# Transformer layer: gated feed-forwards, top-k masked attention, pooling mixer, two halves

A Trainium2 kernel in Tile, and a series of changes to it. Each change is traced through the code, then its result is given.

The kernel runs a feed-forward, a mixer and a second feed-forward over 1024 tokens in two halves of 512, splitting most fp32 matmul operands into a high and a low part for the tensor engine. SBUF and PSUM tiles come from pools by tag; `BUFS` and `PBUFS` give the slots, and the four PSUM tags "fg", "pv", "ba" and "bt" take 3, 1, 2 and 2 banks. The work is written as generators whose yields are charges, and `fill` draws steps of `other` until their charges cover those of `main`, which fixes the code order. The scheduler derives data order from the accesses, gives slots of one tag in code order, and `tc.issue_after` adds order among instructions of one engine. Intermediate operands pass between phases through DRAM tiles such as `p_dr`, `k_dr`, `q_dr` and `m_dr`.

## The inputs

The reference program's inputs, by name, type and shape:

~~~text
x: float32 [1, 1024, 1024]
ffn1_norm: float32 [1, 1024]
ffn1_w_gate: float32 [1, 1024, 2816]
ffn1_w_up: float32 [1, 1024, 2816]
ffn1_w_down: float32 [1, 2816, 1024]
mix_norm: float32 [1, 1024]
w_in: float32 [1, 1024, 2372]
q_norm: float32 [1, 64]
k_norm: float32 [1, 64]
pool_w: float32 [1, 4, 128, 128]
pool_scale: float32 [1, 512]
w_out: float32 [1, 1024, 1024]
ffn2_norm: float32 [1, 1024]
ffn2_w_gate: float32 [1, 1024, 2816]
ffn2_w_up: float32 [1, 1024, 2816]
ffn2_w_down: float32 [1, 2816, 1024]
~~~

## The kernel

This version passes the check below. Parts that the changes do not touch are left out, as marked.

~~~python
from contextlib import ExitStack, nullcontext
import numpy as np
import concourse.bass as bass
import concourse.tile as tile
from concourse import mybir
from concourse.masks import make_identity
from concourse._compat import with_exitstack
F32 = mybir.dt.float32
F32R = mybir.dt.float32r
BF16 = mybir.dt.bfloat16
I32 = mybir.dt.int32
AF = mybir.ActivationFunctionType
ALU = mybir.AluOpType
AX = mybir.AxisListType
S = 1024
D = 1024
DFF = 2816
HALF = 512
NK = D // 128
NF = DFF // 128
NH = 8
HD = 64
NEG = -1e30
DIAG = -1e38
TOPK = 256
EPS = 1e-6
C_Q, C_K, C_V, C_I, C_U = 0, 512, 1024, 1536, 1860
N_I = 324
HIGH = 10_000_000
NPIECE = 56
@with_exitstack
def hybrid_layer(ctx: ExitStack, tc: tile.TileContext, x, ffn1_norm, ffn1_w_gate, ffn1_w_up,
# ... lines 33 to 35 left out
    sb = ctx.enter_context(tc.tile_pool(name="sb", bufs=1))
    pp = ctx.enter_context(tc.tile_pool(name="pp", bufs=1, space=bass.MemoryType.PSUM))
    dr = ctx.enter_context(tc.tile_pool(name="dr", bufs=1, space=bass.MemoryType.DRAM))
    BUFS = {"XA": 4, "XB": 4, "x8": 4, "w": 5, "qm": 2, "a": 4, "bw": 3, "R": 4, "sc": 4, "mk": 6, "t": 2,
            "st": 4, "sel": 1, "sm": 3, "st2": 1}
    PBUFS = {"fg": 3, "pv": 1, "ba": 2, "bt": 2}
    uid = [0]
    def t(tag, shape, dt=F32, role=None):
        uid[0] += 1
        return sb.tile(shape, dt, name=f"{role or tag}{uid[0]}", tag=tag, bufs=BUFS.get(tag, 1))
    def bank(tag, role=None):
        uid[0] += 1
        return pp.tile([128, 512], F32, name=f"{role or tag}{uid[0]}", tag=tag, bufs=PBUFS[tag])
    def f(ap):
        return ap.bitcast(F32)
# ... lines 51 to 53 left out
    def mm(o, lhs, rhs, start, stop, goes_on=False):
        last_pe[0] = nc.tensor.matmul(o, lhs, rhs, start=start, stop=stop, skip_group_check=goes_on).ins
    def turn(o, src):
        last_pe[0] = nc.tensor.transpose(o, src, ident).ins
    def mm3(o, lh, ll, rh, rl, start, stop):
        mm(o, lh, rh, start, False)
        mm(o, lh, rl, False, False)
        mm(o, ll, rh, False, stop)
    ident = sb.tile([128, 128], F32, name="ident")
    make_identity(nc, ident)
    diag = sb.tile([128, 128], F32, name="diag")
    gains = sb.tile([128, 3, NK], F32, name="gains")
    pscale = sb.tile([128, 4], F32, name="pscale")
    gqk = sb.tile([128, 2, 2, HD], F32, name="gqk")
    ki = sb.tile([128, S], F32R, name="ki")
    wi = sb.tile([128, 8, 4], F32, name="wi")
    halo = sb.tile([128, 4, 16], F32, name="halo")
    mhalf = sb.tile([128, 8], F32, name="mhalf")
    nc.vector.memset(mhalf, -0.5)
    nc.vector.memset(halo, 0.0)
    q_dr = [dr.tile([4, 2, 128, 2, 256], F32, name=f"q_dr{h}") for h in range(2)]
    qi_dr = [[dr.tile([4, HD, 2, 128], F32, name=f"qi_dr{h}_{i}") for i in range(4)] for h in range(2)]
    k_dr = dr.tile([4, 128, 2, S], F32, name="k_dr")
    v_dr = dr.tile([S, NH, 2, HD], F32, name="v_dr")
    m_dr = [dr.tile([NK, 128, 2, HALF], F32, name=f"m_dr{h}") for h in range(2)]
    x_dr = [dr.tile([HALF, D], F32, name=f"x_dr{h}") for h in range(2)]
    a_dr = dr.tile([NF, 128, S], F32, name="a_dr")
    p_dr = [dr.tile([128, 2, 512], F32, name=f"p_dr{i}") for i in range(NPIECE)]
    xs = [None, None]
    def new_x(h):
        xs[h] = [t("x8", [128, 2, D]) for _ in range(2)]
    def x_at(h, i):
        return xs[h][i // 2][:, i % 2]
    def load_x(h, n=2):
        new_x(h)
        for i in range(0, 4, n):
            r0 = h * HALF + i * 128
            nc.sync.dma_start(xs[h][i // 2][:, i % 2:i % 2 + n],
                              x[0, r0:r0 + n * 128].rearrange("(i p) c -> p i c", p=128))
    def park_x(h):
        for i in range(2):
            nc.sync.dma_start(x_dr[h][i * 256:(i + 1) * 256].rearrange("(i p) c -> p i c", p=128), xs[h][i])
    def fetch_x(h):
        new_x(h)
        for i in range(2):
            nc.sync.dma_start(xs[h][i], x_dr[h][i * 256:(i + 1) * 256].rearrange("(i p) c -> p i c", p=128))
    def bcast(ap, n):
        return bass.AP(tensor=ap.tensor, offset=ap.offset, ap=[[0, 128], [1, n]])
    def load_gains():
        for i, g in enumerate((ffn1_norm, mix_norm, ffn2_norm)):
            nc.sync.dma_start(gains[:, i], g[0].rearrange("(k p) -> p k", p=128))
    def load_consts():
        nc.sync.dma_start(diag, c_diag)
        nc.sync.dma_start(pscale, pool_scale[0].rearrange("(g p) -> p g", p=128))
        for i, g in enumerate((q_norm, k_norm)):
            nc.sync.dma_start(gqk[:, i, 0], bcast(g, HD))
            nc.sync.dma_start(gqk[:, i, 1, :32], bcast(g[0, 32:], 32))
            nc.sync.dma_start(gqk[:, i, 1, 32:], bcast(g[0, :32], 32))
    def rstd_of(ss, n, width):
        r = t("st", [128, 8])
        nc.gpsimd.tensor_scalar(r[:, :n], ss, 1.0 / width, EPS, op0=ALU.mult, op1=ALU.add)
        nc.gpsimd.tensor_tensor(r[:, :n], r[:, :n], mhalf[:, :n], op=ALU.pow)
        return r
    def normed(h, i, tag="sc"):
        xi = t(tag, [128, D])
        junk = t("mk", [128, D], BF16)
        ss = t("st", [128, 8])
        nc.scalar.activation(junk, x_at(h, i), AF.Square, accum_out=ss[:, :1])
        r = rstd_of(ss[:, :1], 1, D)
        nc.vector.tensor_scalar(xi, x_at(h, i), r[:, :1], None, op0=ALU.mult)
        return xi
    def wanted(own, want):
        return want
    def normed_in_place(h, i):
        xi = x_at(h, i)
        junk = t("mk", [128, D], BF16)
        ss = t("st", [128, 8])
        nc.scalar.activation(junk, xi, AF.Square, accum_out=ss[:, :1])
        r = rstd_of(ss[:, :1], 1, D)
        nc.vector.tensor_scalar(xi, xi, r[:, :1], None, op0=ALU.mult)
        return xi
    def norm_transposed(h, which, region, home="sc", tags=("ba", "bt"), says=wanted):
        hT = [t("X" + region, [128, 4, HALF], F32R) for j in range(4)]
        xn = []
        for i in range(4):
            xn.append(normed(h, i, home))
            yield says(0.0, 2.5)
        for k in range(NK):
            ps = bank(tags[k % 2])
            for i in range(4):
                turn(ps[:, i * 128:(i + 1) * 128], xn[i][:, k * 128:(k + 1) * 128])
            hi, lo = hT[k // 4][:, k % 4], hT[2 + k // 4][:, k % 4]
            g = gains[:, which, k:k + 1]
            nc.scalar.activation(hi, ps, AF.Copy, scale=g)
            nc.vector.scalar_tensor_tensor(lo, ps, g, f(hi), op0=ALU.mult, op1=ALU.subtract)
            yield says(0.45, 0.8)
        return [hT[k // 4][:, k % 4] for k in range(NK)], [hT[2 + k // 4][:, k % 4] for k in range(NK)]
    def split(hi, lo, src, eng):
        nc.scalar.copy(hi, src)
        eng.tensor_sub(lo, src, f(hi))
    def rows(ap, n0, n1, c0, c1):
        return ap[0, n0 * 128:n1 * 128, c0:c1].rearrange("(k p) c -> p k c", p=128)
    def mixer_pieces():
        for which in range(3):
            for k in range(NK):
                yield rows(w_in, k, k + 1, (C_Q, C_K, C_V)[which], (C_Q, C_K, C_V)[which] + 512)
        for k in range(NK):
            yield rows(w_in, k, k + 1, C_I, C_I + N_I)
        for g in range(4):
            for kk in range(2):
                yield rows(w_in, 4 * kk, 4 * kk + 4, C_U + g * 128, C_U + (g + 1) * 128)
        for k in range(NK):
            for c in range(2):
                yield rows(w_out, k, k + 1, c * 512, (c + 1) * 512)
    P_QKV, P_I, P_U, P_O = 0, 24, 32, 40
    pieces = enumerate(mixer_pieces())
    def make_piece():
        i, src = next(pieces, (None, None))
        if src is None:
            return
        a, b = src.shape[1:]
        raw = t("mk", [128, 512], role="praw")
        nc.sync.dma_start(raw[:, :a * b].rearrange("p (a b) -> p a b", a=a), src)
        part = [t("mk", [128, 512], F32R, "p") for _ in range(2)]
        with tc.high_priority(offset=HIGH):
            split(part[0][:, :a * b], part[1][:, :a * b], raw[:, :a * b], nc.gpsimd)
        for l in range(2):
            nc.sync.dma_start(p_dr[i][:, l, :a * b], f(part[l][:, :a * b]))
    def get_piece(i, n=512, tag="bw"):
        w = t(tag, [128, 2, 512], F32R, "bw")
        last_sp[0] = nc.sync.dma_start(f(w[:, :, :n]), p_dr[i][:, :, :n]).ins
        return w[:, :, :n]
    def norm_blocks(which):
        small = iter(["R"] * 4 + ["bw"] * 3 + ["a"] * 4 + ["sc"])
        def operand(p):
            if p in "1267":
                x = t("XA" if p in "12" else "XB", [128, 4, HALF], F32R, "B")
                return [x[:, k] for k in range(4)]
            x = [t(next(small), [128, 2, HALF], F32R, "B") for _ in range(2)]
            return [x[k // 2][:, k % 2] for k in range(4)]
        B = {p: (operand(p), operand(p)) for p in "1267543"}
        def turned(h, k):
            ps = bank("bt" if k % 2 else "ba")
            for i in range(4):
                turn(ps[:, i * 128:(i + 1) * 128], xn[i][:, k * 128:(k + 1) * 128])
            return ps, gains[:, which, k:k + 1]
        xn = [normed_in_place(0, i) for i in range(4)]
        for k in range(NK):
            ps, g = turned(0, k)
            hi, lo = (b[k % 4] for b in B["12"[k // 4]])
            nc.scalar.activation(hi, ps, AF.Copy, scale=g)
            nc.vector.scalar_tensor_tensor(lo, ps, g, f(hi), op0=ALU.mult, op1=ALU.subtract)
        yield B
        xn = [normed_in_place(1, i) for i in range(4)]
        b22, t1 = ([t(tag, [128, 2, 512], role=role) for _ in range(2)] for tag, role in (("qm", "b22"), ("w", "t1")))
        b22, t1 = ([x[k // 2][:, k % 2] for k in range(4)] for x in (b22, t1))
        t3 = []
        for k in range(4):
            ps, g = turned(1, 4 + k)
            nc.scalar.activation(b22[k], ps, AF.Copy, scale=g)
            ps, g = turned(1, k)
            nc.vector.scalar_tensor_tensor(t1[k], ps, g, f(B["1"][0][k]), op0=ALU.mult, op1=ALU.subtract)
            t3.append(t("mk", [128, 512], role="t3"))
            nc.vector.scalar_tensor_tensor(t3[k], ps, g, b22[k], op0=ALU.mult, op1=ALU.subtract)
# ... lines 218 to 233 left out
    def first_blocks(W, tags):
        out = {}
        for p, k in (("1", 0), ("2", 4)):
            raw = t("t", [128, 4, 128], role="raw0")
            nc.sync.dma_start(raw, rows(W, k, k + 4, 0, 128))
            out[p] = t(tags[k // 4], [128, 2, 4, 128], F32R, "w0")
            with tc.high_priority(offset=HIGH):
                split(out[p][:, 0], out[p][:, 1], raw, nc.vector)
        return out
# ... lines 243 to 260 left out
    def product(o, w, b, first):
        for k in range(4):
            mm(o, w[:, 0, k], b[0][k], first and k == 0, False, not first)
            mm(o, w[:, 0, k], b[1][k], False, False, not first)
            mm(o, w[:, 1, k], b[0][k], False, k == 3, not first)
# ... lines 266 to 277 left out
        def finish(c, src):
            if gate:
                nc.scalar.activation(g[c], src, AF.Silu)
            else:
                nc.vector.scalar_tensor_tensor(g[c], src, 0.5, g[c], op0=ALU.mult, op1=ALU.mult)
                ff, col = 2 * j + int(c[0]) - 1, (int(c[1]) - 1) * HALF
                nc.sync.dma_start(a_out[ff, :, col:col + HALF], g[c])
        def c22():
            nc.vector.tensor_add(u3, u3, b[3])
            finish("22", u3)
        def add21():
            nc.vector.tensor_add(c21, u2, b[2])
            finish("21", c21)
        def add12():
            nc.vector.tensor_add(u2, u2, b[3])
            finish("12", u2)
# ... lines 294 to 300 left out
        def step(p, w, B):
            n = home[p]
            first = n not in b
            if first:
                b[n] = bank(tags[n])
            product(b[n], w[p], B[p], first)
            done.add(p)
            with tc.high_priority(offset=HIGH):
                for need, name, act in rules:
                    if name not in done and done.issuperset(need if isinstance(need, tuple) else (need,)):
                        act()
                        done.add(name)
        return step
    def expand(which, wg, wu, a_out, each=None):
# ... lines 315 to 320 left out
        B = next(stages)
# ... lines 322 to 346 left out
    GROUPS = [range(k, min(k + 4, NF)) for k in range(0, NF, 4)]
    subs = [(nc.vector,)]
    nsplit = [0]
    def split_shared(hi, lo, src):
        nsplit[0] += 1
        with tc.high_priority(offset=HIGH):
            split(hi, lo, src, subs[0][nsplit[0] % len(subs[0])])
    def down_weights(wd, gr, c):
        wts = []
        for k in range(gr[0], gr[-1] + 1, 2):
            raw = t("R", [128, 2, 512], role="rawd")
            last_raw[0] = nc.sync.dma_start(raw, rows(wd, k, k + 2, c * 512, (c + 1) * 512)).ins
            for j in range(2):
                w = t("w", [128, 2, 512], F32R, "wd")
                split_shared(w[:, 0], w[:, 1], raw[:, j])
                wts.append(w)
        return wts
    def down_group(h, gr, acts, wd, scale, done=None):
        n = len(gr)
        for c in range(2):
            cols = slice(c * 512, (c + 1) * 512)
            wts = down_weights(wd, gr, c)
            for i in range(4):
# ... lines 370 to 374 left out
                with tc.high_priority(offset=HIGH):
                    if scale == 1.0:
                        nc.vector.tensor_add(xo, ps, xo)
                    else:
                        nc.vector.scalar_tensor_tensor(xo, ps, scale, xo, op0=ALU.mult, op1=ALU.add)
                if done is not None and gr[-1] == NF - 1:
                    r0 = h * HALF + i * 128
                    nc.sync.dma_start(done[0, r0:r0 + 128, cols], xo)
                yield 0.68 * n
    def down(h, a_in, wd):
        for gr in GROUPS:
            n = len(gr)
            raw = t("XB", [128, 4, 512], role="rawa")
            nc.sync.dma_start(raw[:, :n], a_in[gr[0]:gr[0] + n, :, h * HALF:(h + 1) * HALF].rearrange("k p c -> p k c"))
            acts = []
            for j in range(n):
                a = t("a", [128, 2, 512], F32R)
                split_shared(a[:, 0], a[:, 1], raw[:, j])
                acts.append(a)
            yield from down_group(h, gr, acts, wd, 1.0)
    def ffn(h, hT, wg, wu, wd, done):
        hi, lo = hT
        def expand2(ff, W):
            wts = []
            for k0 in range(0, NK, 4):
                raw = t("R", [128, 4, 256], role="rawe")
                last_raw[0] = nc.sync.dma_start(raw, rows(W, k0, k0 + 4, ff * 128, (ff + 2) * 128)).ins
                wts.append(raw)
            for e in range(2):
                ps = bank("fg")
                for k0 in range(0, NK, 4):
                    w = t("w", [128, 2, 4, 128], F32R)
                    split_shared(w[:, 0], w[:, 1], wts[k0 // 4][:, :, e * 128:(e + 1) * 128])
                    for k in range(4):
                        mm3(ps, w[:, 0, k], w[:, 1, k], hi[k0 + k], lo[k0 + k], k0 + k == 0, k0 + k == NK - 1)
                yield ps
        pend = None
        for gr in GROUPS:
            acts = []
            for ff in range(gr[0], gr[-1] + 1, 2):
                s2 = []
                for pg in expand2(ff, wg):
                    s = t("t", [128, 512], role="silu")
                    with tc.high_priority(offset=HIGH):
                        nc.scalar.activation(s, pg, AF.Silu)
                    s2.append(s)
                    yield 5.4
                if pend is not None:
                    yield from down_group(*pend)
                    pend = None
                for s, pu in zip(s2, expand2(ff, wu)):
                    a = t("a", [128, 2, 512], F32R)
                    with tc.high_priority(offset=HIGH):
                        nc.vector.tensor_mul(s, s, pu)
                        nc.scalar.copy(a[:, 0], s)
                        subs[0][-1].tensor_sub(a[:, 1], s, f(a[:, 0]))
                    acts.append(a)
                    yield 5.4
            pend = (h, gr, acts, wd, 0.5, done)
        yield from down_group(*pend)
    def out_proj(h, region, last):
        mt = {}
        for k in (4, 5, 6, 7, 0, 1, 2):
            if k % 2 == 0:
                pair = t("X" + region, [128, 2, 2, HALF], F32R)
                n = 1 if k == 2 else 2
                nc.gpsimd.dma_start(pair[:, :n].rearrange("p k l c -> p k (l c)"),
                                    m_dr[h][k:k + n].rearrange("k p l c -> p k (l c)"))
            mt[k] = [pair[:, k % 2, l] for l in range(2)]
        mt[3] = last
        for c in range(2):
            banks = [bank(tag, "op") for tag in ("ba", "ba", "bt", "bt" if h else "pv")]
            for n, k in enumerate((4, 5, 6, 7, 0, 1, 2, 3)):
                with tc.issue_after(last_raw[0]) if c == 0 and n >= 3 else nullcontext():
                    wt = get_piece(P_O + 2 * k + c, tag="bw" if h else "sc")
                hi, lo = mt[k]
                for i in range(4):
                    tok = slice(i * 128, (i + 1) * 128)
                    mm3(banks[i], hi[:, tok], lo[:, tok], wt[:, 0], wt[:, 1], n == 0, n == NK - 1)
                if c == 0 and n == 5:
                    with tc.issue_after(last_sp[0]):
                        fetch_x(h)
                yield 0.0 if h else 1.0
            for i in range(4):
                xo = x_at(h, i)[:, c * 512:(c + 1) * 512]
                nc.vector.tensor_add(xo, banks[i], xo)
            yield 1.0
    def proj(hT, first, n, says, want, tags=("ba", "ba", "bt", "bt")):
        hi, lo = hT
        banks = [bank(tag, "pj") for tag in tags]
        for k in range(NK):
            wt = get_piece(first + k, n)
            for i, b in enumerate(banks):
                tok = slice(i * 128, (i + 1) * 128)
                mm3(b[:, :n], hi[k][:, tok], lo[k][:, tok], wt[:, 0], wt[:, 1], k == 0, k == NK - 1)
            yield says(12 * n * 0.00045, want)
        return banks
    def rope_tables(h):
        cs = t("mk", [128, 4, 2, HD])
        nc.sync.dma_start(cs, c_rope[h])
        return cs
    def index_proj(h, hT, cs, says, home, tags):
        banks = yield from proj(hT, P_I, N_I, says, 0.0, tags)
        for i in range(4):
            g = 4 * h + i
            s = t(home, [128, D], role="ix")
            nc.scalar.copy(s[:, 512:512 + N_I], banks[i][:, :N_I])
            r = s[:, 512:832].rearrange("p (h d) -> p h d", d=HD)
            o = s[:, 0:320].rearrange("p (h d) -> p h d", d=HD)
            m = t("mk", [128, 512])[:, :160].rearrange("p (h d) -> p h d", d=32)
            sh = [128, 5, 2, 16]
            cv = cs[:, i, 0].rearrange("p (a b two) -> p a b two", a=2, two=2)[:, :, :, 0]
            cv = cv[:, None].to_broadcast(sh)
            ns = cs[:, i, 1].rearrange("p (a b two) -> p a b two", a=2, two=2)[:, :, :, 0]
            nc.vector.tensor_mul(o[:, :, 0:32].rearrange("p h (a b) -> p h a b", a=2),
                                 r[:, :, 0:32].rearrange("p h (a b) -> p h a b", a=2), cv)
            nc.vector.tensor_mul(m[:, :, 0:16], r[:, :, 16:32], ns[:, 0:1].to_broadcast([128, 5, 16]))
            nc.vector.tensor_mul(m[:, :, 16:32], r[:, :, 0:16], ns[:, 1:2].to_broadcast([128, 5, 16]))
            nc.vector.tensor_add(o[:, :, 0:32], o[:, :, 0:32], m)
            nc.scalar.copy(o[:, :, 32:64], r[:, :, 32:64])
            nc.scalar.copy(s[:, 320:384], s[:, 256:320])
            nc.scalar.mul(wi[:, g], s[:, 832:836], 2.0 ** -4)
            ps = bank("pv", "it")
            for j in range(3):
                turn(ps[:, j * 128:(j + 1) * 128], s[:, j * 128:(j + 1) * 128])
            q2 = t("mk", [128, 2, 2, 128], F32R)
            pq = ps[:, :256].rearrange("p (a c) -> p a c", a=2)
            nc.scalar.copy(q2[:, :, 0], pq)
            nc.vector.tensor_sub(q2[:, :, 1], pq, f(q2[:, :, 0]))
            nc.sync.dma_start(qi_dr[h][i].rearrange("(a h) d l c -> (h d) a (l c)", a=2),
                              f(q2).rearrange("p a l c -> p a (l c)"))
            k2, pk = ki[:, g * 128:(g + 1) * 128], ps[:, 256:384]
            nc.scalar.copy(k2, pk)
            nc.vector.tensor_sub(k2[64:], pk[64:], f(k2[64:]))
            yield says(0.4, 3.0)
    def parts_of(h):
        if h:
            both = t("a", [128, 2, 512], F32R, "parts")
            return both[:, 0], both[:, 1]
        return t("mk", [128, 512], F32R), t("mk", [128, 512], F32R)
    def qk_proj(h, hT, cs, which, says, want, home, tags):
        banks = yield from proj(hT, P_QKV + 8 * which, 512, says, want, tags)
        for i in range(4):
            s = t(home, [128, D], role="qk")
            tab = t("st2", [128, 2, HD])
            nc.gpsimd.tensor_mul(tab, gqk[:, which], cs[:, i])
            n = s[:, 512:].rearrange("p (h d) -> p h d", d=HD)
            o = s[:, :512].rearrange("p (h d) -> p h d", d=HD)
            with tc.high_priority(offset=HIGH):
                nc.scalar.copy(s[:, 512:], banks[i])
            nc.scalar.activation(s[:, :512], s[:, 512:], AF.Square)
            ss = t("st", [128, 8])
            nc.vector.reduce_sum(ss, o, axis=AX.X)
            r = rstd_of(ss, 8, HD)
            nc.vector.tensor_mul(n, n, r[:, :, None].to_broadcast([128, NH, HD]))
            m = t("mk", [128, 512], role="qm").rearrange("p (h d) -> p h d", d=HD)
            nc.vector.tensor_mul(o, n, tab[:, 0:1].to_broadcast([128, NH, HD]))
            nc.gpsimd.tensor_mul(m[:, :, 0:32], n[:, :, 32:64], tab[:, 1:2, 0:32].to_broadcast([128, NH, 32]))
            nc.gpsimd.tensor_mul(m[:, :, 32:64], n[:, :, 0:32], tab[:, 1:2, 32:64].to_broadcast([128, NH, 32]))
            nc.vector.tensor_add(o, o, m)
            pt = bank("pv", "qt")
            for p in range(4):
                turn(pt[:, p * 128:(p + 1) * 128], s[:, p * 128:(p + 1) * 128])
            hi, lo = parts_of(h)
            nc.scalar.copy(hi, pt)
            nc.vector.tensor_sub(lo, pt, f(hi))
            for l, v in enumerate((hi, lo)):
                if which:
                    dst = k_dr[:, :, l, h * HALF + i * 128:h * HALF + (i + 1) * 128]
                else:
                    dst = q_dr[h][:, i // 2, :, l, i % 2 * 128:(i % 2 + 1) * 128]
                nc.sync.dma_start(dst.rearrange("a p c -> p a c"), f(v).rearrange("p (a c) -> p a c", a=4))
            yield says(0.45, want)
    def v_proj(h, hT, says, want, tags):
        banks = yield from proj(hT, P_QKV + 16, 512, says, want, tags)
        for i in range(4):
            hi, lo = parts_of(h)
            nc.scalar.copy(hi, banks[i])
            nc.vector.tensor_sub(lo, banks[i], f(hi))
            for l, v in enumerate((hi, lo)):
                nc.sync.dma_start(v_dr[h * HALF + i * 128:h * HALF + (i + 1) * 128, :, l], f(v).rearrange("p (h d) -> p h d", d=HD))
            yield says(0.0, want)
    def pool_mixer(h, hT, says, want, home, tag):
        hi, lo = hT
        tiles = []
        for g in range(4):
            ps = bank(tag, "pu")
            for kk in range(2):
                wt = get_piece(P_U + 2 * g + kk).rearrange("p l (a b) -> p l a b", a=4)
                for k in range(4):
                    mm3(ps, wt[:, 0, k], wt[:, 1, k], hi[4 * kk + k], lo[4 * kk + k],
                        kk == 0 and k == 0, kk == 1 and k == 3)
            pwt = t("mk", [128, 144])
            pw, count = pwt[:, :128], pwt[:, 128:]
            nc.sync.dma_start(pw, pool_w[0, g])
            nc.sync.dma_start(count, bcast(c_count[0, g * 16:], 16))
            po = bank("pv", "po")
            ut = t(home, [128, D], role="ut")
            nc.scalar.copy(ut[:, 16:528], ps)
            nc.scalar.copy(ut[:, 0:16], halo[:, g])
            nc.scalar.copy(halo[:, g], ut[:, 512:528])
            win = 2 << g
            for c in range(2):
                u = ut[:, 256 * c:256 * c + 272]
                bufs = [ut[:, 528:800], t("mk", [128, 512])[:, :272]]
                cur, w, b = u, 1, 0
                while w < win:
                    nxt = bufs[b]
                    nc.gpsimd.tensor_add(nxt[:, 2 * w - 1:], cur[:, 2 * w - 1:], cur[:, w - 1:272 - w])
                    cur, w, b = nxt, 2 * w, 1 - b
                o = bufs[b]
                if h == 0 and c == 0:
                    nc.vector.tensor_mul(cur[:, 16:32], cur[:, 16:32], count)
                    nc.vector.scalar_tensor_tensor(o[:, 32:], cur[:, 32:], 1.0 / win, u[:, 32:],
                                                   op0=ALU.mult, op1=ALU.subtract)
                    nc.vector.tensor_sub(o[:, 16:32], cur[:, 16:32], u[:, 16:32])
                else:
                    nc.vector.scalar_tensor_tensor(o[:, 16:], cur[:, 16:], 1.0 / win, u[:, 16:],
                                                   op0=ALU.mult, op1=ALU.subtract)
                mm(po[:, 256 * c:256 * c + 256], pw, o[:, 16:], True, True)
            m = t(home, [128, 2, 512], F32R, "pm")
            nc.scalar.activation(m[:, 0], po, AF.Copy, scale=pscale[:, g:g + 1])
            nc.vector.scalar_tensor_tensor(m[:, 1], po, pscale[:, g:g + 1], f(m[:, 0]),
                                           op0=ALU.mult, op1=ALU.subtract)
            nc.sync.dma_start(m_dr[h][4 + g], f(m))
            yield says(6.5, want)
    def scores(h, i, sc):
        g = 4 * h + i
        n2 = (g // 2 + 1) * 256
        qi = t("qm", [128, 4, 256], F32R)
        for l in range(2):
            nc.gpsimd.dma_start(qi[l * 64:(l + 1) * 64], qi_dr[h][i].rearrange("h d l c -> d h (l c)"))
        for c0 in range(0, n2, 512):
            cw = min(512, n2 - c0)
            o = sc[:, c0:c0 + cw]
            for hd in range(4):
                b = bank("ba")
                for l in range(2):
                    mm(b[:, :cw], qi[:, hd, l * 128:(l + 1) * 128], ki[:, c0:c0 + cw], l == 0, l == 1)
                w = wi[:, g, hd:hd + 1]
                if hd == 0:
                    nc.vector.tensor_scalar(o, b[:, :cw], 0.0, w, op0=ALU.max, op1=ALU.mult)
                else:
                    r = t("mk", [128, 512])
                    nc.scalar.activation(r[:, :cw], b[:, :cw], AF.Relu)
                    nc.vector.scalar_tensor_tensor(o, r[:, :cw], w, o, op0=ALU.mult, op1=ALU.add)
                yield 0.55
        d = sc[:, g * 128:(g + 1) * 128]
        nc.vector.scalar_tensor_tensor(d, diag, DIAG, d, op0=ALU.mult, op1=ALU.add)
    def top_masks(h, tiles, sc, masks):
        m = len(tiles)
        ns = [(4 * h + i + 1) * 128 for i in tiles]
# ... lines 627 to 631 left out
        def count(j, op, thr):
            nc.vector.tensor_scalar(masks[j][:, :ns[j]], sc[j][:, :ns[j]], thr, None, op0=op, op1=ALU.add,
                                    accum_out=cnt[:, j:j + 1])
        def counted(op, thr):
            for j in range(m):
                count(j, op, thr[:, j:j + 1])
        for j in range(m):
            count(j, ALU.is_ge, 0.0)
            nc.vector.memset(goal[:, j:j + 1], float(TOPK) if j < d else float(2 * TOPK - ns[j]))
        nc.vector.tensor_scalar(taken, cnt, float(TOPK), None, op0=ALU.is_ge)
        nc.vector.memset(c[:, dve], -1)
# ... lines 643 to 647 left out
        for bit in range(30, -1, -1):
            for j in range(d, m):
                nc.scalar.activation(masks[j][:, :ns[j]], sc[j][:, :ns[j]], AF.Sign, bias=f(c[:, j:j + 1]),
                                     accum_out=cnt[:, j:j + 1])
            if bit:
# ... lines 653 to 655 left out
            nc.vector.tensor_tensor(taken, cnt, goal, op=ALU.is_lt)
            nc.vector.scalar_tensor_tensor(c, taken, bit, cx if bit else c, op0=ALU.logical_shift_left,
                                           op1=ALU.bitwise_xor)
            yield 0.0
# ... lines 660 to 681 left out
    def causal_mask(i, m):
        if i:
            nc.gpsimd.memset(m[:, :128], 0.0)
        else:
            nc.gpsimd.memset(m[:, 128:256], NEG)
        nc.vector.tensor_scalar(m[:, i * 128:(i + 1) * 128], diag, NEG, None, op0=ALU.mult)
    def attention(h, masks, region):
        n_k = (h + 1) * HALF
        def load_kv(hp):
            ks = t("X" + region, [128, 2, S], F32R)
            vt = t("x8" if hp % 2 else "X" + region, [128, 8, 4 * HD], F32R)
            src = k_dr[hp].rearrange("(a d) l c -> l d a c", a=2)
            for l in range(2):
                nc.gpsimd.dma_start(ks[l * 64:(l + 1) * 64, :, :n_k], src[l, :, :, :n_k])
            nc.gpsimd.dma_start(vt[:, :n_k // 128], v_dr[:n_k, 2 * hp:2 * hp + 2]
                                .rearrange("(k p) h l d -> p k (h l d)", p=128))
            return ks, vt
        def load_q(hp, ql):
            qt = t("qm", [128, 2, 512], F32R)
            src = q_dr[h][hp, ql].rearrange("(a d) l c -> d a (l c)", a=2)
            for l in range(2):
                nc.gpsimd.dma_start(qt[l * 64:(l + 1) * 64], src)
            return qt.rearrange("p a (l c) -> p a l c", l=2)
# ... lines 705 to 728 left out
        def values(hd, ql, nk, sm, vt, o):
            pv = bank("pv")
            n2 = nk // 256
            for k2 in range(n2):
# ... lines 733 to 741 left out
                for kk in range(2):
                    for l in range(2):
                        mm(pv[:, :256], vt[:, 2 * k2 + kk, hd * 128:(hd + 1) * 128],
                           pt[:, l, kk * 256:(kk + 1) * 256],
                           k2 == 0 and kk == 0 and l == 0, k2 == n2 - 1 and kk == 1 and l == 1)
            me, other = slice(hd * 64, hd * 64 + 64), slice(64 - hd * 64, 128 - hd * 64)
            c = slice(ql * 256, ql * 256 + 256)
            nc.scalar.copy(o[me, c], pv[other, :256])
            nc.vector.tensor_add(o[me, c], o[me, c], pv[me, :256])
        pend = None
        for hp in range(4):
            ks, vt = load_kv(hp)
            mo = t("mk", [128, HALF], role="o")
            for ql in range(2):
                nk = 512 * h + 256 * ql + 256
                qt = load_q(hp, ql)
                for hd in range(2):
                    sm = softmax(hd, ql, nk, ks, qt)
                    if pend is not None:
                        pend()
                    yield 7.0 if h else 2.6
                    last = ql == 1 and hd == 1
                    def pend(hd=hd, ql=ql, nk=nk, sm=sm, vt=vt, mo=mo, hp=hp, last=last):
                        values(hd, ql, nk, sm, vt, mo)
                        if last:
                            parts = [t("mk", [128, HALF], F32R, "mo") for _ in range(2)]
                            split(parts[0], parts[1], mo, nc.gpsimd)
                            if hp == 3:
                                return parts
                            for l in range(2):
                                nc.sync.dma_start(m_dr[h][hp, :, l], f(parts[l]))
        last = pend()
        yield 14.0 if h else 4.0
        return last
    def both(a, b, ratio, want):
        due = 0.0
        for _ in a:
            yield want
            due += ratio
            while due >= 1.0:
                due -= 1.0
                w = next(b, None)
                if w is not None:
                    yield w
        yield from b
    def chain(*parts):
        for p in parts:
            yield from p
    strict = [False]
    LAG = 2
    def fill(main, other):
        due, marks = 0.0, []
        while True:
            try:
                due += next(main)
            except StopIteration as e:
                return e.value
            marks.append(last_pe[0])
            mark = marks[max(0, len(marks) - 1 - LAG)]
            while due > 0.0:
                with tc.issue_after(mark) if strict[0] else nullcontext():
                    got = next(other, None)
                due = 0.0 if got is None else due - got
    def rest(other):
        for _ in other:
            pass
    behind, beside = [None], {}
    MINE = ("ba", "ba", "bt", "bt")
    BESIDE = ("fg", "fg", "fg", "bt")
    def projections(h, hT, cs, says, want, homes, tags):
        if not h:
            yield from pool_mixer(h, hT, says, want, homes[0], tags[3])
        yield from qk_proj(h, hT, cs, 1, says, want, homes[1], tags)
        yield from qk_proj(h, hT, cs, 0, says, want, homes[1], tags)
        yield from v_proj(h, hT, says, want, tags)
        if h:
            behind[0] = last_pe[0]
            beside["hT"] = hT
    def new_masks():
        masks = t("x8", [128, 4, S], BF16, "masks")
        return [masks[:, i] for i in range(4)]
    def search(h, masks, todo, sc):
        return top_masks(h, todo, [sc[i] for i in todo], [masks[i] for i in todo])
    def first_mixer():
        hT = yield from norm_transposed(0, 1, "A")
        park_x(0)
        cs = rope_tables(0)
        yield from index_proj(0, hT, cs, wanted, "sc", MINE)
        masks = new_masks()
        two = t("XB", [128, 2, S])
        sc = {2: two[:, 0], 3: two[:, 1]}
        for i in (2, 3):
            yield from scores(0, i, sc[i])
        for i in range(2):
            causal_mask(i, masks[i])
        yield from both(projections(0, hT, cs, wanted, 0.0, ("sc", "sc"), MINE), search(0, masks, [2, 3], sc),
                        1.3, 3.0)
        strict[0] = True
        last = yield from attention(0, masks, "A")
        yield from out_proj(0, "A", last)
    def after(mark, steps):
        while True:
            with tc.issue_after(mark):
                got = next(steps, None)
            if got is None:
                return
            yield got
    filling = [True]
    def either(own, want):
        return own if filling[0] else want
    def second_mixer_opens():
        hT = yield from norm_transposed(1, 1, "B", "a", ("fg", "fg"), either)
        park_x(1)
        cs = rope_tables(1)
        while not strict[0]:
            yield 1.0
        yield from index_proj(1, hT, cs, either, "a", BESIDE)
        yield from projections(1, hT, cs, either, 2.7, ("w", "R"), BESIDE)
    def second_mixer():
        masks = new_masks()
        todo = list(range(4))
        sc = {0: t("sc", [128, S]), 1: t("sc", [128, S])}
        two = t("x8", [128, 2, S])
        sc.update({2: two[:, 0], 3: two[:, 1]})
        for i in todo:
            yield from scores(1, i, sc[i])
        yield from both(search(1, masks, todo, sc), pool_mixer(1, beside["hT"], wanted, 4.0, "sc", "bt"), 0.15, 4.2)
        yield 10.0
        strict[0] = True
        last = yield from attention(1, masks, "B")
        yield from out_proj(1, "B", last)
    expand(0, ffn1_w_gate, ffn1_w_up, a_dr, make_piece)
    load_x(0)
    load_x(1)
    load_consts()
    rest(down(0, a_dr, ffn1_w_down))
    opening = second_mixer_opens()
    other = chain(down(1, a_dr, ffn1_w_down), opening)
    fill(first_mixer(), other)
    hT0 = fill(norm_transposed(0, 2, "A"), other)
    strict[0] = False
    w2 = (ffn2_w_gate, ffn2_w_up, ffn2_w_down)
    filling[0] = False
    for _ in range(8 * 3 + 4 * 3 + 40):
        if behind[0] is not None:
            break
        next(other, None)
    filling[0] = False
    step2 = after(behind[0], ffn(0, hT0, *w2, out))
    fill(other, step2)
    fill(second_mixer(), step2)
    hT1 = fill(norm_transposed(1, 2, "B"), step2)
    strict[0] = False
    rest(step2)
    rest(ffn(1, hT1, *w2, out))
def _consts():
    pos = np.arange(S, dtype=np.float32)
    inv = np.float32(10000.0) ** (-np.arange(32, dtype=np.float32) / np.float32(32))
    ang = (pos[:, None] * inv[None, :].astype(np.float32)).astype(np.float32)
    c, s = np.cos(ang).astype(np.float32), np.sin(ang).astype(np.float32)
    tab = np.stack([np.concatenate([c, c], 1), np.concatenate([-s, s], 1)], 1)
    rope = np.ascontiguousarray(tab.reshape(2, 4, 128, 2, HD).transpose(0, 2, 1, 3, 4))
    diag = np.triu(np.ones((128, 128), np.float32), 1)
    cnt = np.stack([1.0 / np.minimum(np.arange(16) + 1, 2 << g) for g in range(4)]).astype(np.float32)
    return {"rope": rope, "diag": diag, "count": cnt.reshape(1, 64)}
_INS = ["x", "ffn1_norm", "ffn1_w_gate", "ffn1_w_up", "ffn1_w_down", "mix_norm", "w_in", "q_norm", "k_norm",
        "pool_w", "pool_scale", "w_out", "ffn2_norm", "ffn2_w_gate", "ffn2_w_up", "ffn2_w_down"]
_OUTS = [((1, 1024, 1024), "float32")]
def kernel(**inputs):
    import concourse.bacc as bacc
    from concourse.bass_utils import run_bass_kernel_spmd
    nc = bacc.Bacc("TRN2", target_bir_lowering=False, num_devices=1)
    arrays, args = {}, []
    given = {n: np.ascontiguousarray(inputs[n]) for n in _INS}
    given.update(_consts())
    for n, a in given.items():
        arrays[f"in_{n}_dram"] = a
        args.append(nc.dram_tensor(f"in_{n}_dram", a.shape, mybir.dt.from_np(a.dtype), kind="ExternalInput").ap())
    for i, (shape, dtype) in enumerate(_OUTS):
        args.append(nc.dram_tensor(f"out_{i}_dram", shape, mybir.dt.from_np(np.dtype(dtype)),
# ... lines 922 to 927 left out
~~~

## The check

Each version is built for the chip and then run in the instruction-level simulator with its race detector on. The run must end, and the outputs must be finite and agree with the reference within bounds. A version can fail by a data race (a PSUM bank conflict among them), a semaphore race, a deadlock, NaN or inf, wrong values, a read of memory that it has not written, or a refusal by the build. The simulator fills memory that was never written with NaN and refuses most reads of bytes that still belong to an earlier tile. Tile gives a tile its slot at its first write; tiles of one tag take their slots in the order in which the code first writes them, while other ready work may be reordered; a deadlock over slots is found when the kernel is built.

## Change 1, to the kernel above

~~~diff
--- before.py
+++ after.py
@@ -853,8 +853,6 @@
         hT = yield from norm_transposed(1, 1, "B", "a", ("fg", "fg"), either)
         park_x(1)
         cs = rope_tables(1)
-        while not strict[0]:
-            yield 1.0
         yield from index_proj(1, hT, cs, either, "a", BESIDE)
         yield from projections(1, hT, cs, either, 2.7, ("w", "R"), BESIDE)
     def second_mixer():
~~~

The change removes the loop in `second_mixer_opens` that held `index_proj(1, ...)` and the projections after it back until `strict[0]` was set. Two things are to be checked: whether the "bt" bank of `BESIDE` can come free while the first half's `proj` holds banks of `MINE`, and whether the "bw" pieces of both halves, first written in code order, let each `proj` finish.

`fill` draws `other` until its charges cover those of `first_mixer`. `down(1, ...)` charges 40·2.72 + 8·1.36 = 119.68 and the norm 8·0.45 = 3.6, so `index_proj(1, ...)` opens past 123.28. The first mixer charges 16.4 + 12 + 4.4 = 32.8 before `both`, then 3.0 per projection step; the search adds its printed 0.0. Steps 29 to 36 are the eight pieces of `v_proj(0)`. After the third, 125.8 is due, so the second half opens there. `MINE` holds both "bt" banks until all eight pieces are multiplied and drained; the fourth bank of `BESIDE` waits.

"bw" has three slots. The code order is: second-half pieces one and two at 1.75 each, `v_proj(0)` piece four, second-half pieces three and four, `v_proj(0)` piece five. Each piece feeds all four banks, so second-half pieces one and two keep their slots. Piece four of `v_proj(0)` passes through the third slot, which second-half piece three then keeps. Piece five cannot be written, the "bt" banks never drain, and the fourth bank never opens: a deadlock.

Verdict: it deadlocks.

Result: the version deadlocked.

~~~text
DeadlockException: Deadlock detected!
Tile qm1234_7551 (needed by I-7552, InstDMACopy from kernel.py::703) is waiting for a slot of tag 'qm' of pool 'sb' (bufs=2); all of that tag's slots are held by qm1167_7268, qm1181_7333.
Tile st21206_7450 (needed by I-7451, InstTensorTensor from kernel.py::520) is waiting for a slot of tag 'st2' of pool 'sb' (bufs=1); all of that tag's slots are held by st21199_7424.
Tile pj1115_6886 (needed by I-6898, InstMatmult from kernel.py::55) is waiting for a slot of tag 'bt' of pool 'pp' (bufs=2); all of that tag's slots are held by pj1076_6727, pj1077_6728.
Tile bw1120_6943 (needed by I-6944, InstDMACopy from kernel.py::184) is waiting for a slot of tag 'bw' of pool 'sb' (bufs=3); all of that tag's slots are held by bw1116_6887, bw1117_6901, bw1119_6929.
[cut]
~~~

## Change 2, to the kernel above

~~~diff
--- before.py
+++ after.py
@@ -454,7 +454,7 @@
                 if c == 0 and n == 5:
                     with tc.issue_after(last_sp[0]):
                         fetch_x(h)
-                yield 0.0 if h else 1.0
+                yield 0.0
             for i in range(4):
                 xo = x_at(h, i)[:, c * 512:(c + 1) * 512]
                 nc.vector.tensor_add(xo, banks[i], xo)
@@ -535,7 +535,7 @@
             pt = bank("pv", "qt")
             for p in range(4):
                 turn(pt[:, p * 128:(p + 1) * 128], s[:, p * 128:(p + 1) * 128])
-            hi, lo = parts_of(h)
+            hi, lo = t("mk", [128, 512], F32R), t("mk", [128, 512], F32R)
             nc.scalar.copy(hi, pt)
             nc.vector.tensor_sub(lo, pt, f(hi))
             for l, v in enumerate((hi, lo)):
@@ -548,7 +548,7 @@
     def v_proj(h, hT, says, want, tags):
         banks = yield from proj(hT, P_QKV + 16, 512, says, want, tags)
         for i in range(4):
-            hi, lo = parts_of(h)
+            hi, lo = t("mk", [128, 512], F32R), t("mk", [128, 512], F32R)
             nc.scalar.copy(hi, banks[i])
             nc.vector.tensor_sub(lo, banks[i], f(hi))
             for l, v in enumerate((hi, lo)):
@@ -805,18 +805,16 @@
     def rest(other):
         for _ in other:
             pass
-    behind, beside = [None], {}
+    behind = [None]
     MINE = ("ba", "ba", "bt", "bt")
     BESIDE = ("fg", "fg", "fg", "bt")
     def projections(h, hT, cs, says, want, homes, tags):
-        if not h:
-            yield from pool_mixer(h, hT, says, want, homes[0], tags[3])
+        yield from pool_mixer(h, hT, says, want, homes[0], tags[3])
         yield from qk_proj(h, hT, cs, 1, says, want, homes[1], tags)
         yield from qk_proj(h, hT, cs, 0, says, want, homes[1], tags)
         yield from v_proj(h, hT, says, want, tags)
         if h:
             behind[0] = last_pe[0]
-            beside["hT"] = hT
     def new_masks():
         masks = t("x8", [128, 4, S], BF16, "masks")
         return [masks[:, i] for i in range(4)]
@@ -835,7 +833,7 @@
         for i in range(2):
             causal_mask(i, masks[i])
         yield from both(projections(0, hT, cs, wanted, 0.0, ("sc", "sc"), MINE), search(0, masks, [2, 3], sc),
-                        1.3, 3.0)
+                        1.3, 2.5)
         strict[0] = True
         last = yield from attention(0, masks, "A")
         yield from out_proj(0, "A", last)
@@ -853,8 +851,6 @@
         hT = yield from norm_transposed(1, 1, "B", "a", ("fg", "fg"), either)
         park_x(1)
         cs = rope_tables(1)
-        while not strict[0]:
-            yield 1.0
         yield from index_proj(1, hT, cs, either, "a", BESIDE)
         yield from projections(1, hT, cs, either, 2.7, ("w", "R"), BESIDE)
     def second_mixer():
@@ -865,8 +861,8 @@
         sc.update({2: two[:, 0], 3: two[:, 1]})
         for i in todo:
             yield from scores(1, i, sc[i])
-        yield from both(search(1, masks, todo, sc), pool_mixer(1, beside["hT"], wanted, 4.0, "sc", "bt"), 0.15, 4.2)
-        yield 10.0
+        for _ in search(1, masks, todo, sc):
+            yield 3.4
         strict[0] = True
         last = yield from attention(1, masks, "B")
         yield from out_proj(1, "B", last)
~~~

The change moves `pool_mixer(1, ...)` into `projections`, drops the wait on `strict[0]`, puts the second half's parts in "mk", and alters several yields. Two things are to be checked: whether `pool_mixer(1, ...)` reads `halo` only after `pool_mixer(0, ...)` has written it, and whether the "mk", "bt" and "pv" slots taken by the second half's projections come free beside the first mixer's work.

`pool_mixer(0, ...)` opens `projections(0, ...)`, so `nc.scalar.copy(halo[:, g], ut[:, 512:528])` is traced in the first four steps of `both`. `pool_mixer(1, ...)` is traced after `index_proj(1, ...)`, and its `nc.scalar.copy(ut[:, 0:16], halo[:, g])` carries a dependency on that write. The read comes second.

`index_proj(1, ...)` opens past 119.68 for `down(1, ...)` plus 3.6 for the norm, 123.28. After the eighth `v_proj(0)` piece the first mixer stands at 32.8 + 36·2.5 = 122.8. All its "bw" pieces are therefore ahead, and its "bt" banks drain into "mk" parts, ahead of which the second half holds only `cs` in "mk".

Across a yield the projections of the second half keep at most four banks, one of them "bt", and `cs` in "mk". Each step that opens a "pv" bank drains it itself, and a step needs at most two "mk" tiles together, `hi` with `lo` or `pwt` with the pool buffer. The printed lines of `attention` keep `mo`, or two parts at the end, which leaves three of six. While `out_proj(0, ...)` holds "pv" its pieces yield 0.0, so `fill` draws nothing.

Verdict: it passes the check.

Result: the version passed the check.

## Change 3, to the kernel above

~~~diff
--- before.py
+++ after.py
@@ -137,7 +137,7 @@
         xn = []
         for i in range(4):
             xn.append(normed(h, i, home))
-            yield says(0.0, 2.5)
+            yield 2.5
         for k in range(NK):
             ps = bank(tags[k % 2])
             for i in range(4):
@@ -146,7 +146,7 @@
             g = gains[:, which, k:k + 1]
             nc.scalar.activation(hi, ps, AF.Copy, scale=g)
             nc.vector.scalar_tensor_tensor(lo, ps, g, f(hi), op0=ALU.mult, op1=ALU.subtract)
-            yield says(0.45, 0.8)
+            yield 0.8
         return [hT[k // 4][:, k % 4] for k in range(NK)], [hT[2 + k // 4][:, k % 4] for k in range(NK)]
     def split(hi, lo, src, eng):
         nc.scalar.copy(hi, src)
@@ -454,7 +454,7 @@
                 if c == 0 and n == 5:
                     with tc.issue_after(last_sp[0]):
                         fetch_x(h)
-                yield 0.0 if h else 1.0
+                yield 0.0
             for i in range(4):
                 xo = x_at(h, i)[:, c * 512:(c + 1) * 512]
                 nc.vector.tensor_add(xo, banks[i], xo)
@@ -835,7 +835,7 @@
         for i in range(2):
             causal_mask(i, masks[i])
         yield from both(projections(0, hT, cs, wanted, 0.0, ("sc", "sc"), MINE), search(0, masks, [2, 3], sc),
-                        1.3, 3.0)
+                        1.3, 2.5)
         strict[0] = True
         last = yield from attention(0, masks, "A")
         yield from out_proj(0, "A", last)
@@ -853,8 +853,6 @@
         hT = yield from norm_transposed(1, 1, "B", "a", ("fg", "fg"), either)
         park_x(1)
         cs = rope_tables(1)
-        while not strict[0]:
-            yield 1.0
         yield from index_proj(1, hT, cs, either, "a", BESIDE)
         yield from projections(1, hT, cs, either, 2.7, ("w", "R"), BESIDE)
     def second_mixer():
@@ -865,8 +863,7 @@
         sc.update({2: two[:, 0], 3: two[:, 1]})
         for i in todo:
             yield from scores(1, i, sc[i])
-        yield from both(search(1, masks, todo, sc), pool_mixer(1, beside["hT"], wanted, 4.0, "sc", "bt"), 0.15, 4.2)
-        yield 10.0
+        yield from both(search(1, masks, todo, sc), pool_mixer(1, beside["hT"], wanted, 4.0, "sc", "bt"), 0.15, 4.0)
         strict[0] = True
         last = yield from attention(1, masks, "B")
         yield from out_proj(1, "B", last)
~~~

The change gives `norm_transposed` fixed yields, lowers yields in `out_proj` and both mixers, and drops the wait on `strict[0]` and the `yield 10.0`. Two things are to be checked: whether `index_proj(1, ...)` gets its "bt" bank and "bw" pieces wherever `fill` now places it, and whether `behind[0]` and `beside["hT"]` are set before `after` and `second_mixer` use them.

`norm_transposed(1, ...)` now charges 4·2.5 + 8·0.8 = 16.4, so `index_proj(1, ...)` opens only past 119.68 + 16.4 = 136.08. The first mixer has charged 32.8 before `both` and 40·2.5 = 100 in it, 132.8, with 0.0 from the search's printed yield. `strict[0]` is therefore set and `attention(0, ...)` has yielded 2.6 twice, 138.0, when the second half opens. Every piece and drain of `v_proj(0)` is already in the code, so its "bt" banks have no use to come. `out_proj(0, ...)` takes its pieces from "sc" and no printed line of `attention` takes "bw", so the three "bw" slots serve the second half alone, and each piece finds all four of its banks.

`behind[0] = last_pe[0]` and `beside["hT"] = hT` stand after `v_proj` in `projections(1, ...)`. The loop before `after` makes up to 24 + 12 + 40 = 76 calls of `next(other, None)`; the opening has 12 + 12 + 36 = 60 yields in all. Both are set when the loop ends, and `second_mixer` starts later. Without `yield 10.0`, `ffn` steps simply move to later draws.

Verdict: it passes the check.

Result: the version passed the check.

## Change 4, on top of change 3

~~~diff
--- before.py
+++ after.py
@@ -137,7 +137,7 @@
         xn = []
         for i in range(4):
             xn.append(normed(h, i, home))
-            yield 2.5
+            yield says(0.0, 2.5)
         for k in range(NK):
             ps = bank(tags[k % 2])
             for i in range(4):
@@ -146,7 +146,7 @@
             g = gains[:, which, k:k + 1]
             nc.scalar.activation(hi, ps, AF.Copy, scale=g)
             nc.vector.scalar_tensor_tensor(lo, ps, g, f(hi), op0=ALU.mult, op1=ALU.subtract)
-            yield 0.8
+            yield says(0.45, 0.8)
         return [hT[k // 4][:, k % 4] for k in range(NK)], [hT[2 + k // 4][:, k % 4] for k in range(NK)]
     def split(hi, lo, src, eng):
         nc.scalar.copy(hi, src)
@@ -558,7 +558,7 @@
         hi, lo = hT
         tiles = []
         for g in range(4):
-            ps = bank(tag, "pu")
+            ps = bank("bt", "pu")
             for kk in range(2):
                 wt = get_piece(P_U + 2 * g + kk).rearrange("p l (a b) -> p l a b", a=4)
                 for k in range(4):
@@ -569,7 +569,7 @@
             nc.sync.dma_start(pw, pool_w[0, g])
             nc.sync.dma_start(count, bcast(c_count[0, g * 16:], 16))
             po = bank("pv", "po")
-            ut = t(home, [128, D], role="ut")
+            ut = t("sc", [128, D])
             nc.scalar.copy(ut[:, 16:528], ps)
             nc.scalar.copy(ut[:, 0:16], halo[:, g])
             nc.scalar.copy(halo[:, g], ut[:, 512:528])
~~~

The change restores the `says` yields in `norm_transposed` and names "bt" for `ps` and "sc" for `ut` in `pool_mixer`. Two things are to be checked: whether the second half's `index_proj`, reached after a differently charged norm, gets its "bt" bank and "bw" pieces beside the first half's `proj`, and whether `ps` and `ut` find slots at both calls of `pool_mixer`.

`norm_transposed(1, ...)` is again charged 8·0.45 = 3.6, so `index_proj(1, ...)` opens past 119.68 + 3.6 = 123.28. The first mixer stands at 32.8 + 36·2.5 = 122.8 after the eighth piece of `v_proj(0)` and at 125.3 after its first drain. No "bw" piece of `v_proj(0)` is left to write. Its drains of `banks[2]` and `banks[3]` need only "mk" parts. The "mk" tiles of `index_proj(1, ...)` follow its eight pieces, at 123.28 + 14 = 137.28, while `both` ends at 132.8. The drains run, a "bt" bank comes free, and the waiting pieces are multiplied.

`projections` calls `pool_mixer` only under `if not h`, with `homes[0]` = "sc" and `MINE[3]` = "bt"; `second_mixer` passes "sc" and "bt" as well. The literals name the same tags. At the first call `ut` and `m` take two of four "sc" slots; at the second, two score tiles, `ut` and `m` make four. `ps` takes one of two "bt" banks and is copied into `ut` within its own group, before the yield.

Verdict: it passes the check.

Result: the version passed the check.

## Change 5, on top of change 2

~~~diff
--- before.py
+++ after.py
@@ -535,7 +535,7 @@
             pt = bank("pv", "qt")
             for p in range(4):
                 turn(pt[:, p * 128:(p + 1) * 128], s[:, p * 128:(p + 1) * 128])
-            hi, lo = t("mk", [128, 512], F32R), t("mk", [128, 512], F32R)
+            hi, lo = parts_of(h)
             nc.scalar.copy(hi, pt)
             nc.vector.tensor_sub(lo, pt, f(hi))
             for l, v in enumerate((hi, lo)):
@@ -548,7 +548,7 @@
     def v_proj(h, hT, says, want, tags):
         banks = yield from proj(hT, P_QKV + 16, 512, says, want, tags)
         for i in range(4):
-            hi, lo = t("mk", [128, 512], F32R), t("mk", [128, 512], F32R)
+            hi, lo = parts_of(h)
             nc.scalar.copy(hi, banks[i])
             nc.vector.tensor_sub(lo, banks[i], f(hi))
             for l, v in enumerate((hi, lo)):
~~~

The change makes `qk_proj` and `v_proj` take `hi` and `lo` from `parts_of(h)`, so the second half uses one "a" tile in place of two "mk" tiles. Two things are to be checked: whether that tile's "a" slot comes free in code order among the norm, index and `ffn` tiles, and whether both halves keep the slot until both `dma_start` reads end.

"a" has four slots. After the activations of `down(1, ...)` its users come in this order: four `xn` tiles of `norm_transposed(1, ..., "a", ...)`, last read by `turn` at k = 7; four index tiles, each last read within its own step; then eight tiles of the two `qk_proj` calls and four of `v_proj`. The pool and `qk_proj` homes are "w" and "R", and the printed lines of `attention` take no "a". `ffn` starts through `after(behind[0], ...)`, and `behind[0]` is set after the last step of `v_proj`, so no `ffn` tile stands ahead of a part. For its slot each part waits only for the last reads of earlier "a" tiles, and the "fg" banks of `v_proj(1)` drain.

For h = 1, `both[:, 0]` and `both[:, 1]` are views of one tile, whose release depends on all its accessors. Both `dma_start` reads must complete before the slot passes on; the Trainium skill's DMA page makes the full semaphore count the sign of completion. For h = 0 two "mk" tiles are returned, each released by its own store, and with `cs` and `m` they make four of six slots.

Verdict: it passes the check.

Result: the version passed the check.

## Change 6, on top of change 3

~~~diff
--- before.py
+++ after.py
@@ -137,7 +137,7 @@
         xn = []
         for i in range(4):
             xn.append(normed(h, i, home))
-            yield 2.5
+            yield says(0.0, 2.5)
         for k in range(NK):
             ps = bank(tags[k % 2])
             for i in range(4):
@@ -146,7 +146,7 @@
             g = gains[:, which, k:k + 1]
             nc.scalar.activation(hi, ps, AF.Copy, scale=g)
             nc.vector.scalar_tensor_tensor(lo, ps, g, f(hi), op0=ALU.mult, op1=ALU.subtract)
-            yield 0.8
+            yield says(0.45, 0.8)
         return [hT[k // 4][:, k % 4] for k in range(NK)], [hT[2 + k // 4][:, k % 4] for k in range(NK)]
     def split(hi, lo, src, eng):
         nc.scalar.copy(hi, src)
@@ -592,12 +592,12 @@
                     nc.vector.scalar_tensor_tensor(o[:, 16:], cur[:, 16:], 1.0 / win, u[:, 16:],
                                                    op0=ALU.mult, op1=ALU.subtract)
                 mm(po[:, 256 * c:256 * c + 256], pw, o[:, 16:], True, True)
-            m = t(home, [128, 2, 512], F32R, "pm")
+            m = t("sc", [128, 2, 512], F32R)
             nc.scalar.activation(m[:, 0], po, AF.Copy, scale=pscale[:, g:g + 1])
             nc.vector.scalar_tensor_tensor(m[:, 1], po, pscale[:, g:g + 1], f(m[:, 0]),
                                            op0=ALU.mult, op1=ALU.subtract)
             nc.sync.dma_start(m_dr[h][4 + g], f(m))
-            yield says(6.5, want)
+            yield 0.0
     def scores(h, i, sc):
         g = 4 * h + i
         n2 = (g // 2 + 1) * 256
~~~

The change restores the `says` yields in `norm_transposed`, names "sc" for the pool mixer's `m`, and makes each pool group yield 0.0. Two things are to be checked: whether the second half's `index_proj` gets its "bt" bank and "bw" pieces at the point `fill` now reaches, and whether `m` and `ut` fit in "sc" beside the score tiles that `second_mixer` holds.

The `says` charges make `norm_transposed(1, ...)` cost 4·0.0 + 8·0.45 = 3.6, so 119.68 + 3.6 = 123.28 must be covered before `index_proj(1, ...)` opens. `both` replaces the yields of `projections(0, ...)` by 2.5, so the pool's 0.0 does not shift that point. At the eighth piece of `v_proj(0)` the sum is 32.8 + 90 = 122.8, and at its first drain 125.3. The second half opens there, behind every "bw" piece of `v_proj(0)`. The two "bt" banks drain into "mk" parts that come ahead of any "mk" tile of `index_proj(1, ...)`, whose eight pieces alone last until 137.28. The fourth bank and the pieces follow.

Both calls of `pool_mixer` pass "sc" as home, so `m` stays in its tag. In `second_mixer` the tiles `sc[0]` and `sc[1]` keep two of four slots; `ut` and `m` take the other two. `ut` ends no later than the group's last `mm(po...)` and `m` with its store to `m_dr`, neither of which needs a later "sc" tile, so the next group's pair fits. The 0.0 passed on by `both` draws no `ffn` step.

Verdict: it passes the check.

Result: the version passed the check.

## Change 7, on top of change 6

~~~diff
--- before.py
+++ after.py
@@ -592,12 +592,12 @@
                     nc.vector.scalar_tensor_tensor(o[:, 16:], cur[:, 16:], 1.0 / win, u[:, 16:],
                                                    op0=ALU.mult, op1=ALU.subtract)
                 mm(po[:, 256 * c:256 * c + 256], pw, o[:, 16:], True, True)
-            m = t("sc", [128, 2, 512], F32R)
+            m = t(home, [128, 2, 512], F32R, "pm")
             nc.scalar.activation(m[:, 0], po, AF.Copy, scale=pscale[:, g:g + 1])
             nc.vector.scalar_tensor_tensor(m[:, 1], po, pscale[:, g:g + 1], f(m[:, 0]),
                                            op0=ALU.mult, op1=ALU.subtract)
             nc.sync.dma_start(m_dr[h][4 + g], f(m))
-            yield 0.0
+            yield says(6.5, want)
     def scores(h, i, sc):
         g = 4 * h + i
         n2 = (g // 2 + 1) * 256
~~~

The change returns the pool mixer's `m` to the tag passed as `home` and its group yield to `says(6.5, want)`. Two things are to be checked: whether `m` gets a slot under `home` at both calls of `pool_mixer`, and whether the `ffn` steps that `fill` draws for the yield passed on by `both` leave "bt", "pv" and "mk" slots obtainable in code order.

`home` is "sc" at both calls of `pool_mixer`: `homes[0]` of `("sc", "sc")` in `projections(0, ...)`, and the literal in `second_mixer`. `projections(1, ...)` makes no call, under `if not h`. At the first call `ut` and `m` take two of the four slots. At the second, `sc[0]` and `sc[1]` keep two, and `ut` and `m` fill the rest; the next group's tiles wait only for the last `mm(po...)` and the store to `m_dr`, which are already in the code. `m` gets its slot.

In the first call `both` discards the yield and gives 2.5, so the point where `index_proj(1, ...)` opens does not move. In the second, `says` is `wanted`, so 4.0 reaches `fill`, which draws `ffn` steps. At that yield `ps` has been copied into `ut`, `po` into `m`, and `pwt` and the pool buffer have had their last reads: no "bt", "pv" or "mk" tile of the pool is open. The printed `ffn` lines take "R", "w", "fg", "t" and "a", and `down_group` adds its bank into `xo` before each yield. The next group finds its slots.

Verdict: it passes the check.

Result: the version passed the check.

## Change 8, on top of change 5

~~~diff
--- before.py
+++ after.py
@@ -443,10 +443,10 @@
             mt[k] = [pair[:, k % 2, l] for l in range(2)]
         mt[3] = last
         for c in range(2):
-            banks = [bank(tag, "op") for tag in ("ba", "ba", "bt", "bt" if h else "pv")]
+            banks = [bank(tag, "op") for tag in ("ba", "ba", "bt", "bt")]
             for n, k in enumerate((4, 5, 6, 7, 0, 1, 2, 3)):
                 with tc.issue_after(last_raw[0]) if c == 0 and n >= 3 else nullcontext():
-                    wt = get_piece(P_O + 2 * k + c, tag="bw" if h else "sc")
+                    wt = get_piece(P_O + 2 * k + c)
                 hi, lo = mt[k]
                 for i in range(4):
                     tok = slice(i * 128, (i + 1) * 128)
~~~

The change makes `out_proj` use two "bt" banks and the default "bw" pieces for both halves, where the first half used "pv" and "sc". Two things are to be checked: whether both "bt" banks come free for `out_proj(0, ...)` while the second half's projections use that tag, and whether "bw" pieces of the two, first written in code order, let both sets of matmuls finish.

When `out_proj(0, ...)` opens, the first mixer has charged 32.8 + 40·2.5 + 16·2.6 + 4.0 = 178.4. The second half has charged 119.68 + 3.6, then 8·1.75 + 4·0.4 for the index, 4·6.5 for the pool, 164.88 in all, and five pieces of its first `qk_proj` at 2.76 each: 178.70. That projection is open with three of its eight pieces unwritten, and its `BESIDE[3]` bank holds one "bt" slot. `out_proj` takes the other for its third bank, so its fourth bank waits.

"bw" has three slots. All eight pieces of c = 0 yield 0.0, so `fill` draws nothing among them, and the second half's sixth piece stands behind all eight in "bw". Each piece of `out_proj` is read by `mm3` into `banks[3]`, so its first three keep the three slots, and the fourth waits. Those three need the fourth bank, which waits for a "bt" slot. That bank needs the `qk_proj` bank drained, which needs the sixth, seventh and eighth pieces of `qk_proj`. The sixth needs a "bw" slot behind the waiting piece. The circle is closed: a deadlock.

Verdict: it deadlocks.

Result: the version deadlocked.

~~~text
DeadlockException: Deadlock detected!
Tile st21404_8459 (needed by I-8460, InstTensorTensor from kernel.py::520) is waiting for a slot of tag 'st2' of pool 'sb' (bufs=1); all of that tag's slots are held by st21397_8433.
Tile qm1536_9126 (needed by I-9127, InstDMACopy from kernel.py::606) is waiting for a slot of tag 'qm' of pool 'sb' (bufs=2); all of that tag's slots are held by qm1496_8960, qm1517_9045.
Tile bw1358_8164 (needed by I-8165, InstDMACopy from kernel.py::184) is waiting for a slot of tag 'bw' of pool 'sb' (bufs=3); all of that tag's slots are held by bw1355_8122, bw1356_8136, bw1357_8150.
Tile op1354_8121 (needed by I-8133, InstMatmult from kernel.py::55) is waiting for a slot of tag 'bt' of pool 'pp' (bufs=2); all of that tag's slots are held by op1353_8120, pj1313_7903.
[cut]
~~~
